# A change to a kernel

A Trainium2 kernel in raw Bass. Each change is traced through the code before it is run; then its result is given, and at the end why.

## The inputs

From the reference program:

~~~python
D_MODEL = 1024
BATCH = 1
SEQ = 1024
DEPTH = 2
N_A_LAYERS = (DEPTH + 1) // 2
N_B_LAYERS = DEPTH // 2
DEEPNORM_ALPHA = (2.0 * DEPTH) ** 0.25
DEEPNORM_BETA = (8.0 * DEPTH) ** -0.25
LN_EPS = 1e-5
RMS_EPS = 1e-5
GLA_HEADS = 4
GLA_DK_TOTAL = D_MODEL // 2
GLA_DV_TOTAL = D_MODEL
GLA_DK = GLA_DK_TOTAL // GLA_HEADS
GLA_DV = GLA_DV_TOTAL // GLA_HEADS
GLA_GATE_RANK = 16
GLA_GATE_TAU = 16.0
GLA_CHUNK = 64
GLA_IN = 2 * GLA_DK_TOTAL + 2 * GLA_DV_TOTAL + GLA_GATE_RANK
SWA_GROUPS = ((128, 1), (512, 4), (2048, 16))
SWA_N_GROUPS = len(SWA_GROUPS)
SWA_HEAD_DIM = 128
SWA_Q_HEADS = 8
SWA_KV_HEADS = 2
SWA_REP = SWA_Q_HEADS // SWA_KV_HEADS
SWA_OUT = SWA_Q_HEADS * SWA_HEAD_DIM
SWA_Q_TOTAL = SWA_N_GROUPS * SWA_OUT
SWA_IN = SWA_Q_TOTAL + SWA_OUT
SWA_KV_HALF = SWA_N_GROUPS * SWA_KV_HEADS * SWA_HEAD_DIM
SWA_KV_TOTAL = 2 * SWA_KV_HALF
SWA_BLOCK = 128
ROPE_THETA = 10000.0
N_MIXERS = 2
RMS_EPS_2 = 1e-6
Q_BLOCK = 128
MAX_POS_OFFSET = 4096
DA_HEADS = 8
def setup_inputs(seed=0):
    out = dict(first_inputs(seed))
    for name, value in second_inputs(seed + 1).items():
        if name != "x":
            out[name + "_2"] = value
    return out
def setup_inputs(seed=0):
    import zlib
    import numpy as np
    out = dict(_drawn_inputs(seed))
    spreads = {}
    factors = {'gla_w_a2': 2.706,
     'gla_b_a2': 6.492,
     'gla_norm_g': 8.0,
     'norm_g0_2': 6.451,
     'lam_q1_2': 7.681,
     'lam_k1_2': 5.957,
     'lam_q2_2': 5.891,
     'lam_k2_2': 8.0,
     'subln_g_2': 6.041,
     'ada_b1_2': 5.0,
     'norm_g1_2': 8.0,
     'q_a_norm_g_2': 8.0,
     'kv_a_norm_g_2': 8.0,
     'final_norm_g_2': 2.965}
    for name, (base, spread) in spreads.items():
        noise = np.random.default_rng([zlib.crc32(name.encode()), seed]).standard_normal(out[name].shape)
        drawn = base * np.exp(spread * noise) if base else spread * noise
        out[name] = __import__('jax').numpy.asarray(drawn.astype(out[name].dtype))
    for name, factor in factors.items():
        out[name] = (out[name] * factor).astype(out[name].dtype)
    return out
~~~

## The kernel

This version passes the check below. Parts that the changes do not touch are left out, as marked.

~~~python
import math
from collections import namedtuple
from contextlib import ExitStack
import numpy as np
import concourse.bass as bass
from concourse import mybir
F32 = mybir.dt.float32
F32R = mybir.dt.float32r
I32 = mybir.dt.int32
ALU = mybir.AluOpType
ACT = mybir.ActivationFunctionType
AX = mybir.AxisListType
P = 128
S = 1024
D = 1024
KT = D // P
NT = S // P
HALF = 512
# ... lines 19 to 22 left out
GLA_HEADS, GLA_DK, GLA_DV, CHUNK, GLA_RANK, GLA_TAU = 4, 128, 256, 64, 16, 16.0
# ... lines 24 to 26 left out
DA_HEADS, DA_QK = 8, 64
MLA_HEADS, MLA_Q_LORA, MLA_KV_LORA, MLA_NOPE, MLA_ROPE = 8, 384, 256, 128, 64
LAMBDA_INIT = 0.8 - 0.6 * math.exp(-0.3 * 0)
SLOTS = dict(gate=2, gla=6 * GLA_HEADS, out0=8, swa=SWA_KV * (6 + 16), out1=8, da=4 * DA_HEADS, out2=8,
# ... lines 31 to 35 left out
N_SLOTS = _n
# ... lines 37 to 55 left out
def weight_stream(nc, g, block, name, per=2):
    lo, hi = FIRST[name] + 4, min(FIRST[name] + SLOTS[name] + 4, N_SLOTS)
# ... lines 58 to 78 left out
def split_slots(nc, pool, g, name):
    lo, hi = FIRST[name] + 2, min(FIRST[name] + SLOTS[name] + 2, N_SLOTS)
# ... lines 81 to 84 left out
def project_half(nc, g, dst, u, half, x_hi, x_lo, k_tiles=range(KT), first_block=0, signal=None):
    n = len(k_tiles)
    for j, k in enumerate(k_tiles):
        w_hi = g.w_hi[:, u, (first_block + j) * P:(first_block + j + 1) * P]
        w_lo = g.w_lo[:, u, (first_block + j) * P:(first_block + j + 1) * P]
        cols = slice(half * HALF, (half + 1) * HALF)
        nc.tensor.matmul(dst, w_hi, x_hi[:, k, cols], start=(j == 0), stop=False)
        nc.tensor.matmul(dst, w_hi, x_lo[:, k, cols], start=False, stop=False)
        mm = nc.tensor.matmul(dst, w_lo, x_hi[:, k, cols], start=False, stop=(j == n - 1))
    if signal is not None:
        mm.then_inc(signal, 1)
    return mm
# ... lines 97 to 101 left out
    s0 = FIRST["gate"]
# ... lines 103 to 172 left out
def gla_phase(nc, g):
    s0 = FIRST["gla"]
    N_ROWS = 48
    with ExitStack() as ctx:
        sb = lambda n, shape, dt=F32: ctx.enter_context(nc.sbuf_tensor(n, shape, dt))
        q_t, k_t, v_t = sb("gla_q", [P, S]), sb("gla_k", [P, S]), sb("gla_v_t", [P, S])
# ... lines 179 to 200 left out
        at = g.at
# ... lines 202 to 217 left out
        def _(pe):
# ... lines 219 to 236 left out
            def head(h, last):
# ... lines 238 to 452 left out
        def _(dve):
# ... lines 454 to 495 left out
            for h in range(GLA_HEADS):
# ... lines 497 to 539 left out
                last = b.rearrange("p o (n w) -> p (o n) w", w=CHUNK)
# ... lines 541 to 582 left out
def out_phase(nc, g, idx):
    s0 = FIRST[f"out{idx}"]
# ... lines 585 to 587 left out
    with ExitStack() as ctx:
        sb = lambda n, shape, dt=F32: ctx.enter_context(nc.sbuf_tensor(f"out{idx}_" + n, shape, dt))
        own_hi, own_lo = sb("w_hi", [P, KT - 2, S], F32R), sb("w_lo", [P, KT - 2, S], F32R)
        sq, tmp = sb("squares", [P, 2, HALF]), sb("scaled", [P, 2, HALF])
        acc = sb("sum", [P, 2, HALF])
        rs = sb("rstd", [P, 1 + both, HALF])
# ... lines 594 to 602 left out
        at, t = g.at, g.o_t
        residual = g.x_t if idx == 0 else g.x_res
        cols = (slice(0, HALF), slice(HALF, S))
        bank = lambda b: at[:, b * HALF:(b + 1) * HALF]
# ... lines 607 to 648 left out
        def _(pool):
            def split(slot, hi, lo):
                u = slot % 2
                pool.wait_ge(g.raw_full[u], 16 * (slot // 2 + 1))
                pool.sem_inc(g.split_begun, 1)
                nc.gpsimd.tensor_scalar(hi, g.w_raw[:, u, :], 1.0, 0.0, ALU.mult, ALU.add)
                pool.drain()
                nc.gpsimd.tensor_tensor(lo, g.w_raw[:, u, :], hi, ALU.subtract).then_inc(g.w_ready, 1)
                pool.drain()
                pool.sem_inc(g.raw_free, 1)
# ... lines 659 to 943 left out
def swa_phase(nc, g):
    s0 = FIRST["swa"]
    HEADS = SWA_HEADS // SWA_KV
    PER_KV = 6 + 4 * HEADS
    G = len(SWA_GROUPS)
    STEPS = [(gr, range(t, t + n)) for gr in range(G) for n in [4 if gr == 2 else 2] for t in range(0, NT, n)]
    N = len(STEPS)
    LAST_OF = [max(i for i in range(N) if STEPS[i][0] == gr) + 1 for gr in range(G)]
    ROPES = G + G * HEADS
    with ExitStack() as ctx:
        sb = lambda n, shape, dt=F32: ctx.enter_context(nc.sbuf_tensor(n, shape, dt))
        keys, vals, qs = sb("swa_k", [P, G, S]), sb("swa_v", [P, G, NT, P]), sb("swa_q", [P, G, S])
        swp = sb("swa_swapped", [P, 2, S])
        pb, pt = sb("swa_p", [P, N, HALF]), sb("swa_p_t", [P, 2, 4, P])
        cos, sin, band, blocks = g.swa_cos, g.swa_sin, g.swa_band, g.swa_blocks
        nm, den, fac = (sb("swa_" + n, [P, G * NT]) for n in ("neg_max", "den", "factors"))
# ... lines 960 to 969 left out
        bank = lambda b: g.at[:, b * HALF:(b + 1) * HALF]
        out = g.at[:, S:2 * S]
        cols = (slice(0, HALF), slice(HALF, S))
# ... lines 973 to 998 left out
        def _(sp):
# ... lines 1000 to 1006 left out
            def head(kv, hh, h, nxt):
# ... lines 1008 to 1034 left out
        def _(pool):
# ... lines 1036 to 1051 left out
            def head(kv, hh, h, nxt):
                z = kv * PER_KV + 9
                nz = hh * G + (kv * (G + ROPES) + 9)
                split_slot(nc, pool, g, s0 + z + 2, hh * 4)
                if nxt:
                    for j in range(G):
                        if j == 1:
                            pool.wait_ge(m.total_ready, h + 1)
                        split_slot(nc, pool, g, s0 + z + 3 + j, hh * 4)
                        if j == 1:
                            pool.wait_ge(m.p_ready, h * N + N)
                        rope(nxt, j, nz + j)
            sequence(pool, alone, head)
        @block.tensor
        def _(pe):
# ... lines 1067 to 1108 left out
            def head(kv, hh, h, nxt):
# ... lines 1110 to 1119 left out
                def scores(i):
                    gr, ts = STEPS[i]
                    d = SWA_STRIDE[gr]
                    if ts[0] == 0:
                        pe.wait_ge(m.rope_ready, hh * G + (kv * ROPES + G + gr + 1))
                    pe.wait_ge(m.sm_done, h * N + (i + 1))
                    w = HALF // len(ts)
                    for j, t in enumerate(ts):
                        q = residue_tile(qs[:, gr, :], d, t)
                        if t == 0 and w == 2 * P:
                            nc.tensor.matmul(bank(i % 2)[:, 0:P], q, keys[:, gr, 0:P], start=True, stop=True)
                            mm = nc.tensor.matmul(bank(i % 2)[:, P:2 * P], q, keys[:, gr, 0:P], start=True, stop=True)
                        else:
                            mm = nc.tensor.matmul(bank(i % 2)[:, j * w:(j + 1) * w], q, keys[:, gr, (t + 1) * P - w:(t + 1) * P],
                                                  start=True, stop=True)
                    mm.then_inc(m.s_done, 1)
                def turn_p(i):
                    pe.wait_ge(m.p_ready, h * N + (i + 1))
                    pe.wait_ge(m.pt_evac, h * N + (i + 1))
                    for j, (t, kt, col) in enumerate(parts(i)):
                        mm = nc.tensor.transpose(turn(i % 2)[:, j * P:(j + 1) * P], pb[:, i, col:col + P], g.ident[:, :])
                    mm.then_inc(m.t_done, 1)
# ... lines 1142 to 1180 left out
        def _(act):
# ... lines 1182 to 1215 left out
            def head(kv, hh, h, nxt):
# ... lines 1217 to 1273 left out
        def _(dve):
# ... lines 1275 to 1293 left out
            def head(kv, hh, h, nxt):
# ... lines 1295 to 1377 left out
def da_phase(nc, g):
    s0 = FIRST["da"]
    SCALE = DA_QK ** -0.5
    L, HEADS = 4, DA_HEADS
    with ExitStack() as ctx:
        sb = lambda n, shape, dt=F32: ctx.enter_context(nc.sbuf_tensor("da_" + n, shape, dt))
        own = (slice(0, DA_QK), slice(DA_QK, P))
        cols = (slice(0, HALF), slice(HALF, S))
        q_hi, q_lo, k_hi, k_lo = (sb(n, [P, 2, S], F32R) for n in ("q_hi", "q_lo", "k_hi", "k_lo"))
        v = sb("v", [P, 2, NT, P])
        raw, swp = sb("raw", [P, 2, S]), sb("swapped", [P, 2, S])
        p, p1, pt = sb("p", [P, 2, S]), sb("p_second", [P, S]), sb("p_t", [P, NT, P])
        o, rs = sb("o", [P, HALF]), sb("o_rstd", [P, HALF])
        lam_in, prod, dots = sb("lambda_vectors", [P, 4, DA_QK]), sb("lambda_products", [P, 2, DA_QK]), sb("lambda_dots", [P, 2])
        nm, den, rd = sb("neg_max", [P, 4]), sb("den", [P, 4]), sb("rden", [P, 4])
        v_t = swp[:, 0, :]
# ... lines 1394 to 1398 left out
        bank = lambda c, half: g.at[:, c * S + half * HALF:c * S + (half + 1) * HALF]
# ... lines 1400 to 1404 left out
        def heads(engine, head):
            head(0, 0, True, False)
            with engine.Fori(0, (HEADS - 2) // 2) as i:
                head(i * 2 + 1, 1, False, False)
                head(i * 2 + 2, 0, False, False)
            head(HEADS - 1, 1, False, True)
# ... lines 1411 to 1451 left out
        def _(pe):
# ... lines 1453 to 1477 left out
            def scores(h, u, n):
                if n == 0:
                    pe.wait_ge(m.lo_ready, h * 2 + 4)
                pe.wait_ge(m.exps, h * (2 * NT) + (2 * n + 1))
                tile = slice(n * P, (n + 1) * P)
                for half in range(2):
                    for c in range(2):
                        nc.tensor.matmul(bank(c, half), q_hi[own[c], u, tile], k_hi[own[c], u, cols[half]], start=True, stop=False)
                    for c in range(2):
                        nc.tensor.matmul(bank(c, half), q_lo[own[c], u, tile], k_hi[own[c], u, cols[half]], start=False, stop=False)
                    for c in range(2):
                        mm = nc.tensor.matmul(bank(c, half), q_hi[own[c], u, tile], k_lo[own[c], u, cols[half]], start=False, stop=True)
                mm.then_inc(m.s_done, 1)
            def turn_p(h, n, j):
                if j == 0:
                    pe.wait_ge(m.p_ready, h * NT + (n + 1))
                pe.wait_ge(m.t_evac, h * (2 * NT) + (2 * n + j + 1))
                for t in range(4 * j, 4 * j + 4):
                    mm = nc.tensor.transpose(turn_bank[:, (t % 4) * P:(t % 4 + 1) * P], p[:, n % 2, t * P:(t + 1) * P], g.ident[:, :])
                mm.then_inc(m.t_done, 1)
            def output(h, u, n):
                pe.wait_ge(m.t_evac, h * (2 * NT) + (2 * n + 3))
                if n == 0:
                    pe.wait_ge(m.v_ready, h * 2 + 2)
                if n % 4 == 0:
                    pe.wait_ge(m.o_evac, h * 2 + (n // 4 + 1))
                for t in range(NT):
                    mm = nc.tensor.matmul(out_bank[:, (n % 4) * P:(n % 4 + 1) * P], v[:, u, t, :], pt[:, t, :],
                                          start=(t == 0), stop=(t == NT - 1))
                mm.then_inc(m.pv_done, 1)
# ... lines 1508 to 1510 left out
            def head(h, u, first, last):
# ... lines 1512 to 1550 left out
        def _(act):
# ... lines 1552 to 1556 left out
            nc.scalar.activation(dots[:, :], dots[:, :], ACT.Exp).then_inc(m.exp_ready, 1)
            def take(hh, e):
# ... lines 1559 to 1561 left out
                else:
                    act.wait_ge(g.slot_done, hh * L + (s0 + l + 1))
                if l < 2:
                    if half == 0:
                        act.wait_ge(m.lo_ready, hh * 2 + (l + 1))
                    nc.scalar.copy(raw[:, l, cols[half]], proj(half)).then_inc(m.j_act, 1)
                elif l == 2:
                    if half == 0:
                        act.wait_ge(m.rope_ready, hh * 2 + 1)
                    nc.scalar.copy(v_t[:, cols[half]], proj(half)).then_inc(m.j_act, 1)
                else:
                    nc.scalar.activation(g.o_t[:, bass.ds(hh, 1), cols[half]], proj(half), ACT.Tanh, scale=0.5).then_inc(m.th_ready, 1)
            def high(hh, u, l):
                act.wait_ge(m.rope_ready, hh * 2 + (l + 1))
                dst, scale = ((q_hi, SCALE), (k_hi, 1.0))[l]
                nc.scalar.activation(dst[:, u, :], raw[:, l, :], ACT.Copy, scale=scale).then_inc(m.hi_ready, 1)
            def take_values(hh, u, j):
                act.wait_ge(m.vt_done, hh * 2 + (j + 1))
                nc.scalar.copy(v[:, u, 4 * j:4 * j + 4, :].rearrange("p t d -> p (t d)"), turn_bank).then_inc(m.v_ready, 1)
            def take_p(h, n, j):
                act.wait_ge(m.t_done, h * (2 * NT) + (2 * n + j + 1))
                if j == 0:
                    act.wait_ge(m.pv_done, h * NT + (n + 1))
                nc.scalar.copy(pt[:, 4 * j:4 * j + 4, :].rearrange("p t d -> p (t d)"), turn_bank).then_inc(m.t_evac, 1)
            def exp(h, n, c):
                col = 2 * (n % 2) + c
                act.wait_ge(m.nm_ready, h * (2 * NT) + (2 * n + c + 1))
                nc.scalar.activation(p1[:, :] if c else p[:, n % 2, :], map_banks(c), ACT.Exp, bias=nm[:, col:col + 1],
                                     accum_out=den[:, col:col + 1]).then_inc(m.exps, 1)
            def take_o(h, half, first):
                act.wait_ge(m.pv_done, h * NT + (4 * half + 5))
                if not (first and half == 0):
                    act.wait_ge(m.final, h * 2 + half)
                nc.scalar.activation(rs[:, :], out_bank, ACT.Square).then_inc(m.sq_ready, 1)
                nc.scalar.copy(o[:, :], out_bank).then_inc(m.o_evac, 1)
            def rstd(h, half):
                act.wait_ge(m.ss_done, h * 2 + (half + 1))
                nc.scalar.activation(rs[:, :], turn_bank, ACT.Ln, scale=1.0 / P, bias=vec(g, "eps2")).then_inc(m.ss_taken, 1)
                act.drain()
                nc.scalar.activation(rs[:, :], rs[:, :], ACT.Exp, scale=-0.5).then_inc(m.rs_ready, 1)
            def head(h, u, first, last):
                for n in range(NT):
                    if n == 0:
                        take(h, 7)
                    elif not last:
                        take(h + 1, n - 1)
                    if n == 1 and not first:
                        rstd(h - 1, 1)
                    if n == 4:
                        rstd(h, 0)
                    if n in (6, 7) and not last:
                        take_values(h + 1, 1 - u, n - 6)
                    nxt = (h, n + 1) if n < NT - 1 else None if last else (h + 1, 0)
                    take_p(h, n, 0)
                    if nxt:
                        exp(*nxt, 0)
                    take_p(h, n, 1)
                    if nxt:
                        exp(*nxt, 1)
                    if n in (4, 5) and not last:
                        high(h + 1, 1 - u, n - 4)
                    if n == 3:
                        take_o(h, 0, first)
                    if n == NT - 1:
                        take_o(h, 1, first)
# ... lines 1627 to 1640 left out
        def _(dve):
            dve.sem_inc(m.j_dve, 2)
            dve.sem_inc(m.lo_ready, 2)
# ... lines 1644 to 1649 left out
            nc.vector.tensor_tensor(g.neg_lambda[:, :], dots[:, 1:2], dots[:, 0:1], ALU.subtract)
            dve.drain()
            nc.vector.tensor_scalar(g.neg_lambda[:, :], g.neg_lambda[:, :], LAMBDA_INIT, None, ALU.subtract)
            nc.vector.tensor_scalar(g.subln[:, :], vec(g, "subln"), 1.0 - LAMBDA_INIT, None, ALU.mult)
            dve.drain()
            def low(hh, u, l):
                dve.wait_ge(m.hi_ready, hh * 2 + (l + 1))
                dst, hi, scale = ((q_lo, q_hi, SCALE), (k_lo, k_hi, 1.0))[l]
                nc.vector.scalar_tensor_tensor(out=dst[:, u, :], in0=raw[:, l, :], scalar=scale, in1=hi[:, u, :], op0=ALU.mult, op1=ALU.subtract)\
                    .then_inc(m.lo_ready, 1)
            def gate(hh, half):
                dve.wait_ge(m.th_ready, hh * 2 + (half + 1))
                nc.vector.scalar_tensor_tensor(out=o_half(hh, half), in0=o_half(hh, half), scalar=1.0, in1=proj(half), op0=ALU.add, op1=ALU.mult)\
                    .then_inc(m.j_dve, 1)
            def negative_max(h, n, c):
                col = 2 * (n % 2) + c
                if c == 0:
                    dve.wait_ge(m.s_done, h * NT + (n + 1))
                nc.vector.tensor_reduce(nm[:, col:col + 1], map_banks(c), AX.X, ALU.max, negate=True).then_inc(m.nm_ready, 1)
            def combine(h, n):
                b = n % 2
                dve.wait_ge(m.exps, h * (2 * NT) + (2 * n + 3))
                nc.vector.reciprocal(rd[:, 2 * b:2 * b + 2], den[:, 2 * b:2 * b + 2])
                dve.drain()
                nc.vector.tensor_tensor(rd[:, 2 * b + 1:2 * b + 2], rd[:, 2 * b + 1:2 * b + 2], g.neg_lambda[:, :], ALU.mult)
                nc.vector.tensor_scalar(p[:, b, :], p[:, b, :], rd[:, 2 * b:2 * b + 1], None, ALU.mult)
                dve.drain()
                nc.vector.scalar_tensor_tensor(out=p[:, b, :], in0=p1[:, :], scalar=rd[:, 2 * b + 1:2 * b + 2],
                                               in1=p[:, b, :], op0=ALU.mult, op1=ALU.add).then_inc(m.p_ready, 1)
            def final(h, half):
                dve.wait_ge(m.rs_ready, h * 2 + (half + 1))
                nc.vector.scalar_tensor_tensor(out=o[:, :], in0=o[:, :], scalar=g.subln[:, :], in1=rs[:, :], op0=ALU.mult, op1=ALU.mult)
                dve.drain()
                nc.vector.tensor_tensor(o_half(h, half), o_half(h, half), o[:, :], ALU.mult).then_inc(m.final, 1)
            def head(h, u, first, last):
                for n in range(NT):
                    if n == 0:
                        gate(h, 1)
                    if n == NT - 1 and not last:
                        gate(h + 1, 0)
                    nxt = (h, n + 1) if n < NT - 1 else None if last else (h + 1, 0)
                    if nxt:
                        negative_max(*nxt, 0)
                        negative_max(*nxt, 1)
                    if n in (5, 6) and not last:
                        low(h + 1, 1 - u, n - 5)
                    if n == 2 and not first:
                        final(h - 1, 1)
                    if n == 5:
                        final(h, 0)
                    if nxt:
                        combine(*nxt)
            low(0, 0, 0)
            low(0, 0, 1)
            gate(0, 0)
            negative_max(0, 0, 0)
            negative_max(0, 0, 1)
            combine(0, 0)
            heads(dve, head)
            final(HEADS - 1, 1)
            dve.drain()
def mla_in_phase(nc, g):
    s0 = FIRST["mla_in"]
    N_Q, N_KV = MLA_Q_LORA // P, MLA_KV_LORA // P
# ... lines 1714 to 1722 stand in the diff
        @block.sync
        def _(sp):
            weight_stream(nc, g, block, "mla_in")(sp)
        @block.gpsimd
        def _(pool):
            with pool.Fori(0, 3) as i:
                for u in range(2):
                    split_slot(nc, pool, g, s0 + 2 + u, i * 2)
            pool.wait_ge(m.swapped, 1)
            nc.gpsimd.tensor_tensor(swp[:, :], swp[:, :], g.sin[:, :], ALU.mult).then_inc(m.turned, 1)
            with pool.Fori(0, 4) as i:
                for u in range(2):
                    split_slot(nc, pool, g, s0 + 8 + u, i * 2)
        @block.tensor
        def _(pe):
            def square_sums(l):
                base = 0 if l < N_Q else S
                pe.wait_ge(m.evac, l + 1)
                for half in range(2):
                    c = slice(half * HALF, (half + 1) * HALF)
                    mm = nc.tensor.matmul(at[:, base + half * HALF:base + (half + 1) * HALF], g.ones[:, :], sq[:, l % 2, c],
                                          start=l in (0, N_Q), stop=l in (N_Q - 1, N_L - 1))
                mm.then_inc(m.ss_done, 1)
            for l in range(1, N_L + 1):
                pe.wait_ge(g.w_ready, s0 + l + 1)
                if l >= 2:
                    pe.wait_ge(m.evac, l - 1)
                for half in range(2):
                    project_half(nc, g, g.pj[:, l % 2, half * HALF:(half + 1) * HALF], l % 2, half, g.x_hi, g.x_lo,
# ... lines 1752 to 1759 stand in the diff
                    pe.wait_ge(m.gate_done, i * 2 + (u + 1))
                    for half in range(2):
                        project_half(nc, g, g.pj[:, u, half * HALF:(half + 1) * HALF], u, half, g.x_hi, g.x_lo,
                                     signal=g.slot_done if half else None)
        @block.scalar
        def _(act):
            def rstd(j, n):
                act.wait_ge(m.ss_done, (N_Q, N_L)[j])
                nc.scalar.activation(rs[:, j, :], at[:, j * S:(j + 1) * S], ACT.Ln, scale=1.0 / (n * P), bias=vec(g, "eps2"))
                act.drain()
                nc.scalar.activation(rs[:, j, :], rs[:, j, :], ACT.Exp, scale=-0.5).then_inc(m.rs_ready, 1)
            for l in range(N_L):
                act.wait_ge(g.slot_done, s0 + l + 1)
                nc.scalar.copy(raw[:, l, :], g.pj[:, l % 2, :])
                if l >= 2:
                    act.wait_ge(m.ss_done, l - 1)
                nc.scalar.activation(sq[:, l % 2, :], g.pj[:, l % 2, :], ACT.Square).then_inc(m.evac, 1)
            act.wait_ge(g.slot_done, s0 + N_L + 1)
            swap_halves(nc, swp[:, :], g.pj[:, N_L % 2, :]).then_inc(m.swapped, 1)
            rstd(0, N_Q)
# ... lines 1780 to 1798 stand in the diff
            for l in range(N_L):
                if l in (0, N_Q):
                    dve.wait_ge(m.rs_ready, 1 if l == 0 else 2)
                gain = vec(g, "q_a_norm", l) if l < N_Q else vec(g, "kv_a_norm", l - N_Q)
                nc.vector.scalar_tensor_tensor(out=raw[:, l, :], in0=raw[:, l, :], scalar=gain, in1=rs[:, int(l >= N_Q), :],
# ... lines 1804 to 1818 stand in the diff
    N_Q, N_KV = MLA_Q_LORA // P, MLA_KV_LORA // P
# ... lines 1820 to 1839 stand in the diff
        @block.gpsimd
        def _(pool):
            for j in range(PAIRS):
                if j % 2 == 0:
                    split_slot(nc, pool, g, s0 + 2 + j // 2, 0)
                pool.wait_ge(m.swapped, j + 1)
                nc.gpsimd.tensor_tensor(swp[:, j % 2, :], swp[:, j % 2, :], g.sin[:, :], ALU.mult).then_inc(m.turned, 1)
            with pool.Fori(0, PAIRS) as i:
                for u in range(2):
# ... lines 1849 to 1993 stand in the diff
        @block.sync
        def _(sp):
            for u in range(2):
                sp.wait_ge(g.raw_full[u], 16 * (last // 2))
def build(nc, d, stop=None):
    g = Program(d)
    ctx = ExitStack()
    with ctx:
        sb = lambda n, shape, dt=F32: ctx.enter_context(nc.sbuf_tensor(n, shape, dt))
        sem = lambda n: ctx.enter_context(nc.semaphore(n))
        g.x_hi, g.x_lo = sb("x_hi", [P, KT, S], F32R), sb("x_lo", [P, KT, S], F32R)
        g.w_hi, g.w_lo = sb("w_hi", [P, 2, S], F32R), sb("w_lo", [P, 2, S], F32R)
        g.w_raw = sb("w_raw", [P, 2, S])
        g.o_t = sb("o_t", [P, KT, S])
        g.vecs, g.ident, g.ones = sb("vecs", [P, N_VECS]), sb("ident", [P, P]), sb("ones", [P, P])
        g.mod = sb("modulation", [P, 48])
        g.pj = ctx.enter_context(nc.psum_tensor("pj", [P, 2, S], F32))
        g.at = ctx.enter_context(nc.psum_tensor("at", [P, 2 * S], F32))
        g.raw_full = [sem("raw_full0"), sem("raw_full1")]
        g.raw_free, g.split_begun, g.w_ready, g.slot_done = (sem(n) for n in ("raw_free", "split_begun", "w_ready", "slot_done"))
# ... lines 2014 to 2017 left out
        with ExitStack() as gla:
            g.b = gla.enter_context(nc.sbuf_tensor("gate_cumsum", [P, GLA_HEADS, S], F32))
            g.level_mask = gla.enter_context(nc.sbuf_tensor("level_mask", [P, len(LEVELS) + 1, P], F32))
# ... lines 2021 to 2026 left out
        with ExitStack() as swa:
            own = lambda n, width: swa.enter_context(nc.sbuf_tensor(n, [P, width], F32))
            g.swa_cos, g.swa_sin, g.swa_band, g.swa_blocks = own("swa_cos", S), own("swa_sin", S), own("swa_band", 6 * P), own("swa_blocks", P)
# ... lines 2030 to 2035 left out
        g.cos, g.sin = sb("rope_cos", [P, S]), sb("rope_sin", [P, S])
        out_phase(nc, g, 1)
        if stop == "out1":
            return drain_stream(nc, g, "out1")
        nc.clear_and_free_semaphores(sorted(set(free) - set(nc.free_semaphores)))
        nc.all_engine_barrier()
        g.neg_lambda, g.subln = sb("neg_lambda", [P, 1]), sb("subln_scaled", [P, 1])
        da_phase(nc, g)
        if stop == "da":
            return drain_stream(nc, g, "da")
        out_phase(nc, g, 2)
# ... lines 2047 to 2054 stand in the diff
def slots_of(w):
    c = w.shape[1]
    return w.reshape(KT, P, c // P, P).transpose(2, 1, 0, 3).reshape(c // P, P, KT * P)
def layout(inputs):
    a = {n: np.asarray(v) for n, v in inputs.items()}
    f = np.float32
    slots = np.zeros((N_SLOTS, P, D), f)
    w = a["gla_w_in"][0]
    hk, hv = GLA_HEADS * GLA_DK, GLA_HEADS * GLA_DV
    gate = np.zeros((D, P), f)
    gate[:, :GLA_RANK] = w[:, 2 * hk + 2 * hv:]
    slots[0] = slots_of(gate)[0]
    slots[1, :GLA_RANK, :hk] = a["gla_w_a2"][0]
    q, k, v, z = (slots_of(w[:, i:j]) for i, j in ((0, hk), (hk, 2 * hk), (2 * hk, 2 * hk + hv), (2 * hk + hv, 2 * hk + 2 * hv)))
    at = FIRST["gla"]
# ... lines 2070 to 2076 left out
    at = FIRST["swa"]
# ... lines 2078 to 2089 left out
    w, n_l, at = a["w_in1_2"], MLA_Q_LORA + MLA_KV_LORA, FIRST["mla_in"]
    k_pe = w[:, n_l:n_l + MLA_ROPE]
    slots[at:at + 14] = np.concatenate([slots_of(w[:, :n_l]), slots_of(np.concatenate([k_pe, k_pe], 1)), slots_of(w[:, n_l + MLA_ROPE:])])
    w_q = a["w_q_b_2"].reshape(3, P, MLA_HEADS, MLA_NOPE + MLA_ROPE)
    w_kv = a["w_kv_b_2"].reshape(2, P, MLA_HEADS, 2, P)
    at = FIRST["mla"]
# ... lines 2096 to 2098 left out
    for h in range(MLA_HEADS):
# ... lines 2100 to 2102 left out
    half = P // 2
    inv = (f(10000.0) ** (-(np.arange(half, dtype=f) * f(2.0)) / f(P))).astype(f)
    ang = (np.arange(S, dtype=f)[None, :] * inv[:, None]).astype(f)
    cos, sin = np.cos(ang).astype(f), np.sin(ang).astype(f)
# ... lines 2107 to 2158 left out
~~~

## The check

Each version is built for the chip and then run in the instruction-level simulator with its race detector on. The run must end, and the outputs must be finite and agree with the reference within bounds. A version can fail by a data race, a semaphore race, a deadlock, NaN or inf, wrong values, a read of memory that it has not written, or a refusal by the build. The simulator fills memory that was never written with NaN and refuses most reads of bytes that still belong to an earlier tile.

## Change 1, to the kernel above

~~~diff
--- before.py
+++ after.py
@@ -1714,9 +1714,10 @@
     N_L = N_Q + N_KV
     with ExitStack() as ctx:
         sb = lambda n, shape, dt=F32: ctx.enter_context(nc.sbuf_tensor("mla_" + n, shape, dt))
-        raw, sq, rs = sb("latents", [P, N_L, S]), sb("latent_squares", [P, 2, S]), sb("latent_rstd", [P, 2, S])
+        sq, rs = sb("latent_squares", [P, 2, S]), sb("latent_rstd", [P, 2, S])
+        raw = g.o_t[:, KT - N_L:KT, :]
         rot, swp = sb("pe_cosined", [P, S]), sb("pe_swapped", [P, S])
-        names = "evac ss_done rs_ready swapped cosined turned th_ready gate_done normed hi_ready pe_rotated pe_hi_ready".split()
+        names = "evac ss_done rs_ready swapped turned th_ready gate_done normed hi_ready pe_rotated pe_hi_ready".split()
         m = semaphores(nc, "mla_in_", names)
         block = ctx.enter_context(nc.Block())
         at = g.at
@@ -1752,8 +1753,6 @@
                                  signal=g.slot_done if half else None)
                 square_sums(l - 1)
             pe.wait_ge(m.evac, N_L)
-            pe.wait_ge(m.swapped, 1)
-            pe.wait_ge(m.cosined, 1)
             with pe.Fori(0, KT // 2) as i:
                 for u in range(2):
                     pe.wait_ge(g.w_ready, i * 2 + (s0 + N_L + 2 + u))
@@ -1780,19 +1779,19 @@
             rstd(1, N_KV)
             act.wait_ge(m.pe_rotated, 1)
             nc.scalar.copy(g.k_pe_hi[:, :], rot[:, :]).then_inc(m.pe_hi_ready, 1)
+            for l in range(N_L):
+                act.wait_ge(m.normed, l + 1)
+                nc.scalar.copy(g.lat_hi[:, l, :], raw[:, l, :]).then_inc(m.hi_ready, 1)
             with act.Fori(0, KT // 2) as i:
                 for u in range(2):
                     act.wait_ge(g.slot_done, i * 2 + (s0 + N_L + 2 + u))
                     nc.scalar.activation(g.o_t[:, bass.ds(i * 2 + u, 1), :], g.pj[:, u, :], ACT.Tanh, scale=0.5).then_inc(m.th_ready, 1)
-            act.wait_ge(m.normed, N_L)
-            for l in range(N_L):
-                nc.scalar.copy(g.x_hi[:, l, :], raw[:, l, :]).then_inc(m.hi_ready, 1)
         @block.vector
         def _(dve):
-            dve.sem_inc(m.gate_done, 2)
+            dve.sem_inc(m.gate_done, 1)
             dve.wait_ge(g.slot_done, s0 + N_L + 1)
             dve.wait_ge(m.swapped, 1)
-            nc.vector.tensor_tensor(rot[:, :], g.pj[:, N_L % 2, :], g.cos[:, :], ALU.mult).then_inc(m.cosined, 1)
+            nc.vector.tensor_tensor(rot[:, :], g.pj[:, N_L % 2, :], g.cos[:, :], ALU.mult).then_inc(m.gate_done, 1)
             dve.drain()
             dve.wait_ge(m.turned, 1)
             nc.vector.tensor_tensor(rot[:, :], rot[:, :], swp[:, :], ALU.add).then_inc(m.pe_rotated, 1)
@@ -1804,15 +1803,15 @@
                                                op0=ALU.mult, op1=ALU.mult).then_inc(m.normed, 1)
             dve.wait_ge(m.pe_hi_ready, 1)
             nc.vector.tensor_tensor(g.k_pe_lo[:, :], rot[:, :], g.k_pe_hi[:, :], ALU.subtract)
+            for l in range(N_L):
+                dve.wait_ge(m.hi_ready, l + 1)
+                nc.vector.tensor_tensor(g.lat_lo[:, l, :], raw[:, l, :], g.lat_hi[:, l, :], ALU.subtract)
             with dve.Fori(0, KT // 2) as i:
                 for u in range(2):
                     dve.wait_ge(m.th_ready, i * 2 + (u + 1))
                     o = g.o_t[:, bass.ds(i * 2 + u, 1), :].rearrange("p o s -> p (o s)")
                     nc.vector.scalar_tensor_tensor(out=o, in0=o, scalar=1.0, in1=g.pj[:, u, :], op0=ALU.add, op1=ALU.mult)\
                         .then_inc(m.gate_done, 1)
-            for l in range(N_L):
-                dve.wait_ge(m.hi_ready, l + 1)
-                nc.vector.tensor_tensor(g.x_lo[:, l, :], raw[:, l, :], g.x_hi[:, l, :], ALU.subtract)
 def mla_phase(nc, g):
     s0 = FIRST["mla"]
     SCALE = (MLA_NOPE + MLA_ROPE) ** -0.5
@@ -1820,20 +1819,27 @@
     PAIRS = MLA_HEADS // 2
     with ExitStack() as ctx:
         sb = lambda n, shape, dt=F32: ctx.enter_context(nc.sbuf_tensor("mla_" + n, shape, dt))
-        q_hi, q_lo, k_hi, k_lo = (sb(n, [P, S], F32R) for n in ("q_hi", "q_lo", "k_hi", "k_lo"))
-        v = sb("v", [P, NT, P])
-        swp, q_pe = sb("q_pe_swapped", [P, 2, S]), sb("q_pe", [P, PAIRS, S])
-        pe_both = sb("q_pe_hi_lo", [P, 2, S], F32R)
+        q_hi, q_lo, k_hi, k_lo = (g.x_hi[:, j, :] for j in range(4))
+        pe_both = g.x_lo
+        p, pt = sb("p", [P, 2, S]), sb("p_t", [P, 2, S])
+        v, v_t = sb("v", [P, NT, P]), sb("v_t", [P, S])
+        swp, q_pe = p, pt
         own = (slice(0, MLA_ROPE), slice(MLA_ROPE, P))
-        p, pt = sb("p", [P, 2, S]), sb("p_t", [P, 2, NT, P])
-        v_t = p[:, 0, :]
         mx, nm, den, rd = sb("max", [P, 2]), sb("neg_max", [P, 2]), sb("den", [P, 2]), sb("rden", [P, 2])
-        names = ("swapped cosined turned pe_ready pe_hi_ready pair_ready hi_ready lo_ready proj_done vt_done vt_copied v_ready s_done nm_ready exps p_ready "
+        names = ("swapped cosined turned pe_ready pe_hi_ready hi_ready lo_ready proj_done vt_done vt_copied v_ready s_done nm_ready exps p_ready "
                  "t_done pt_evac pv_done o_taken").split()
         m = semaphores(nc, "mla_", names)
         block = ctx.enter_context(nc.Block())
         at = g.at
+        cols = (slice(0, HALF), slice(HALF, S))
+        q_bank, k_bank, v_bank, out = at[:, 0:S], at[:, S:2 * S], g.pj[:, 0, :], g.pj[:, 1, :]
         pe_banks = (g.pj[:, 0, :], g.pj[:, 1, :], at[:, 0:S], at[:, S:2 * S])
+        def heads(engine, head):
+            with engine.Fori(0, PAIRS - 1) as i:
+                head(i, 0, False)
+                head(i, 1, False)
+            head(PAIRS - 1, 0, False)
+            head(PAIRS - 1, 1, True)
         @block.sync
         def _(sp):
             weight_stream(nc, g, block, "mla")(sp)
@@ -1849,145 +1855,187 @@
                     split_slot(nc, pool, g, s0 + 4 + u, i * 2)
         @block.tensor
         def _(pe):
+            def project(bank, u, k_tiles, first_block, signal):
+                for half in range(2):
+                    project_half(nc, g, bank[:, cols[half]], u, half, g.lat_hi, g.lat_lo, k_tiles, first_block, signal=signal if half else None)
+            def project_q(u):
+                project(q_bank, u, range(N_Q), 0, m.proj_done)
+            def project_k(u):
+                project(k_bank, u, range(N_Q, N_Q + N_KV), N_Q, m.proj_done)
+            def project_v(u):
+                project(v_bank, u, range(N_Q, N_Q + N_KV), N_Q + N_KV, g.slot_done)
             for j in range(PAIRS):
                 if j % 2 == 0:
                     pe.wait_ge(g.w_ready, s0 + j // 2 + 1)
-                for half in range(2):
-                    project_half(nc, g, pe_banks[j][:, half * HALF:(half + 1) * HALF], j // 2, half, g.x_hi, g.x_lo,
-                                 range(N_Q), N_Q * (j % 2), signal=m.proj_done if half and j % 2 == 0 else g.slot_done if half else None)
-            pe.wait_ge(m.swapped, PAIRS)
-            pe.wait_ge(m.cosined, PAIRS)
-            with pe.Fori(0, PAIRS) as i:
-                for u in range(2):
-                    h = i * 2 + u
-                    pe.wait_ge(g.w_ready, h + (s0 + 3))
-                    pe.wait_ge(m.pt_evac, h * NT + 1)
+                project(pe_banks[j], j // 2, range(N_Q), N_Q * (j % 2), g.slot_done if j % 2 else m.proj_done)
+            pe.wait_ge(g.w_ready, s0 + 3)
+            pe.wait_ge(m.swapped, 3)
+            pe.wait_ge(m.cosined, 3)
+            project_q(0)
+            pe.wait_ge(m.swapped, 4)
+            pe.wait_ge(m.cosined, 4)
+            project_k(0)
+            project_v(0)
+            def head(i, u, last):
+                h = i * 2 + u
+                def scores(n):
+                    if n == 0:
+                        pe.wait_ge(m.lo_ready, h + 1)
+                    elif n >= 2:
+                        pe.wait_ge(m.exps, h * NT + (n - 1))
+                    tile = slice(n * P, (n + 1) * P)
                     for half in range(2):
-                        project_half(nc, g, g.pj[:, 0, half * HALF:(half + 1) * HALF], u, half, g.x_hi, g.x_lo,
-                                     range(N_Q), 0, signal=m.proj_done if half else None)
-                    pe.wait_ge(m.o_taken, h + 1)
-                    for half in range(2):
-                        project_half(nc, g, g.pj[:, 1, half * HALF:(half + 1) * HALF], u, half, g.x_hi, g.x_lo,
-                                     range(N_Q, N_Q + N_KV), N_Q, signal=m.proj_done if half else None)
-                    for half in range(2):
-                        project_half(nc, g, at[:, half * HALF:(half + 1) * HALF], u, half, g.x_hi, g.x_lo,
-                                     range(N_Q, N_Q + N_KV), N_Q + N_KV, signal=g.slot_done if half else None)
+                        c = cols[half]
+                        dst = at[:, (n % 2) * S:(n % 2 + 1) * S][:, c]
+                        nc.tensor.matmul(dst, q_hi[:, tile], k_hi[:, c], start=True, stop=False)
+                        nc.tensor.matmul(dst, q_hi[:, tile], k_lo[:, c], start=False, stop=False)
+                        nc.tensor.matmul(dst, q_lo[:, tile], k_hi[:, c], start=False, stop=False)
+                        q_rot = pe_both[:, h, tile]
+                        nc.tensor.matmul(dst, q_rot, g.k_pe_hi[:, c], start=False, stop=False)
+                        mm = nc.tensor.matmul(dst, q_rot, g.k_pe_lo[:, c], start=False, stop=True)
+                    mm.then_inc(m.s_done, 1)
+                def turn_v():
                     pe.wait_ge(m.vt_copied, h + 1)
                     for t in range(NT):
-                        mm = nc.tensor.transpose(at[:, S + t * P:S + (t + 1) * P], v_t[:, t * P:(t + 1) * P], g.ident[:, :])
+                        mm = nc.tensor.transpose(v_bank[:, t * P:(t + 1) * P], v_t[:, t * P:(t + 1) * P], g.ident[:, :])
                     mm.then_inc(m.vt_done, 1)
-                    for n in range(NT + 2):
-                        if n < NT:
-                            if n == 0:
-                                pe.wait_ge(m.lo_ready, h + 1)
-                                pe.wait_ge(m.pair_ready, i + 1)
-                            elif n == 1:
-                                pe.wait_ge(m.v_ready, h + 1)
-                            else:
-                                pe.wait_ge(m.exps, h * NT + (n - 1))
-                            for half in range(2):
-                                cols = slice(half * HALF, (half + 1) * HALF)
-                                dst = at[:, (n % 2) * S + half * HALF:(n % 2) * S + (half + 1) * HALF]
-                                tile = slice(n * P, (n + 1) * P)
-                                nc.tensor.matmul(dst, q_hi[:, tile], k_hi[:, cols], start=True, stop=False)
-                                nc.tensor.matmul(dst, q_hi[:, tile], k_lo[:, cols], start=False, stop=False)
-                                nc.tensor.matmul(dst, q_lo[:, tile], k_hi[:, cols], start=False, stop=False)
-                                nc.tensor.matmul(dst, pe_both[:, u, tile], g.k_pe_hi[:, cols], start=False, stop=False)
-                                mm = nc.tensor.matmul(dst, pe_both[:, u, tile], g.k_pe_lo[:, cols], start=False, stop=True)
-                            mm.then_inc(m.s_done, 1)
-                        if n >= 2:
-                            pe.wait_ge(m.pt_evac, h * NT + n)
-                            for t in range(NT):
-                                mm = nc.tensor.matmul(g.pj[:, 1, (n - 2) * P:(n - 1) * P], v[:, t, :], pt[:, n % 2, t, :],
-                                                      start=(t == 0), stop=(t == NT - 1))
-                            mm.then_inc(m.pv_done, 1)
-                        if 1 <= n <= NT:
-                            pe.wait_ge(m.p_ready, h * NT + n)
-                            if n >= 2:
-                                pe.wait_ge(m.pt_evac, h * NT + n)
-                            for t in range(NT):
-                                mm = nc.tensor.transpose(g.pj[:, 0, t * P:(t + 1) * P], p[:, (n - 1) % 2, t * P:(t + 1) * P], g.ident[:, :])
-                            mm.then_inc(m.t_done, 1)
+                def turn_p(n):
+                    pe.wait_ge(m.p_ready, h * NT + (n + 1))
+                    if n == 0:
+                        pe.wait_ge(m.v_ready, h + 1)
+                    else:
+                        pe.wait_ge(m.pt_evac, h * NT + n)
+                    for t in range(NT):
+                        mm = nc.tensor.transpose(g.pj[:, 0, t * P:(t + 1) * P], p[:, n % 2, t * P:(t + 1) * P], g.ident[:, :])
+                    mm.then_inc(m.t_done, 1)
+                def output(n):
+                    pe.wait_ge(m.pt_evac, h * NT + (n + 1))
+                    if n == 0:
+                        pe.wait_ge(m.o_taken, h + 1)
+                    for t in range(NT):
+                        mm = nc.tensor.matmul(out[:, n * P:(n + 1) * P], v[:, t, :], pt[:, n % 2, t * P:(t + 1) * P],
+                                              start=(t == 0), stop=(t == NT - 1))
+                    mm.then_inc(m.pv_done, 1)
+                scores(0)
+                turn_v()
+                scores(1)
+                turn_p(0)
+                for n in range(2, NT):
+                    scores(n)
+                    output(n - 2)
+                    turn_p(n - 1)
+                if not last:
+                    pe.wait_ge(g.w_ready, h + (s0 + 4))
+                    pe.wait_ge(m.exps, h * NT + (NT - 1))
+                    project_q(1 - u)
+                output(NT - 2)
+                turn_p(NT - 1)
+                if not last:
+                    pe.wait_ge(m.exps, h * NT + NT)
+                    project_k(1 - u)
+                output(NT - 1)
+                if not last:
+                    project_v(1 - u)
+            for h in range(MLA_HEADS):
+                head(h // 2, h % 2, h == MLA_HEADS - 1)
         @block.scalar
         def _(act):
-            act.sem_inc(m.pt_evac, 1)
+            def split_pair(j):
+                act.wait_ge(m.pe_ready, j + 1)
+                for c in range(2):
+                    hi = nc.scalar.copy(pe_both[own[c], 2 * j + c, :], q_pe[own[c], j % 2, :])
+                hi.then_inc(m.pe_hi_ready, 1)
             for j in range(PAIRS):
                 if j % 2 == 0:
                     act.wait_ge(m.proj_done, j // 2 + 1)
                 else:
                     act.wait_ge(g.slot_done, s0 + j // 2 + 1)
                 if j >= 2:
-                    act.wait_ge(m.pe_ready, j - 1)
+                    split_pair(j - 2)
                 swap_halves(nc, swp[:, j % 2, :], pe_banks[j]).then_inc(m.swapped, 1)
-            act.wait_ge(m.pe_ready, PAIRS)
-            with act.Fori(0, PAIRS) as i:
-                for u in range(2):
-                    h = i * 2 + u
-                    if u == 0:
-                        for c in range(2):
-                            hi = nc.scalar.copy(pe_both[own[c], c, :], q_pe[own[c], bass.ds(i, 1), :].rearrange("p o s -> p (o s)"))
-                        hi.then_inc(m.pe_hi_ready, 1)
-                    act.wait_ge(m.proj_done, h * 2 + (2 + 1))
-                    nc.scalar.copy(q_hi[:, :], g.pj[:, 0, :]).then_inc(m.hi_ready, 1)
-                    act.wait_ge(m.proj_done, h * 2 + (2 + 2))
-                    nc.scalar.copy(k_hi[:, :], g.pj[:, 1, :]).then_inc(m.hi_ready, 1)
-                    act.wait_ge(g.slot_done, h + (s0 + 3))
-                    nc.scalar.copy(v_t, at[:, 0:S]).then_inc(m.vt_copied, 1)
-                    act.wait_ge(m.vt_done, h + 1)
-                    nc.scalar.copy(v[:, :, :].rearrange("p t d -> p (t d)"), at[:, S:2 * S]).then_inc(m.v_ready, 1)
-                    for n in range(NT + 1):
-                        if n < NT:
-                            b = n % 2
-                            if n >= 2:
-                                act.wait_ge(m.t_done, h * NT + (n - 1))
-                            act.wait_ge(m.nm_ready, h * NT + (n + 1))
-                            nc.scalar.activation(p[:, b, :], at[:, b * S:(b + 1) * S], ACT.Exp, bias=nm[:, b:b + 1],
-                                                 scale=SCALE, accum_out=den[:, b:b + 1]).then_inc(m.exps, 1)
-                        if n >= 1:
-                            act.wait_ge(m.t_done, h * NT + n)
-                            if n >= 3:
-                                act.wait_ge(m.pv_done, h * NT + (n - 2))
-                            nc.scalar.copy(pt[:, (n - 1) % 2, :, :].rearrange("p t d -> p (t d)"), g.pj[:, 0, :]).then_inc(m.pt_evac, 1)
+            split_pair(2)
+            split_pair(3)
+            def take_q(h):
+                act.wait_ge(m.proj_done, h * 2 + (2 + 1))
+                nc.scalar.copy(q_hi, q_bank).then_inc(m.hi_ready, 1)
+            def take_kv(h):
+                act.wait_ge(m.proj_done, h * 2 + (2 + 2))
+                nc.scalar.copy(k_hi, k_bank).then_inc(m.hi_ready, 1)
+                act.wait_ge(g.slot_done, h + (s0 + 3))
+                nc.scalar.copy(v_t[:, :], v_bank).then_inc(m.vt_copied, 1)
+            def head(i, u, last):
+                h = i * 2 + u
+                for n in range(NT + 1):
+                    if n < NT:
+                        b = n % 2
+                        if n >= 2:
+                            act.wait_ge(m.t_done, h * NT + (n - 1))
+                        act.wait_ge(m.nm_ready, h * NT + (n + 1))
+                        nc.scalar.activation(p[:, b, :], at[:, b * S:(b + 1) * S], ACT.Exp, bias=nm[:, b:b + 1],
+                                             scale=SCALE, accum_out=den[:, b:b + 1]).then_inc(m.exps, 1)
+                        if n == 0:
+                            act.wait_ge(m.vt_done, h + 1)
+                            nc.scalar.copy(v[:, :, :].rearrange("p t d -> p (t d)"), v_bank).then_inc(m.v_ready, 1)
+                    elif not last:
+                        take_q(h + 1)
+                    if n >= 1:
+                        act.wait_ge(m.t_done, h * NT + n)
+                        if n >= 3:
+                            act.wait_ge(m.pv_done, h * NT + (n - 2))
+                        nc.scalar.copy(pt[:, (n - 1) % 2, :], g.pj[:, 0, :]).then_inc(m.pt_evac, 1)
+                if not last:
+                    take_kv(h + 1)
+            take_q(0)
+            take_kv(0)
+            heads(act, head)
         @block.vector
         def _(dve):
             dve.sem_inc(m.o_taken, 1)
+            def lower_pair(j):
+                dve.wait_ge(m.pe_hi_ready, j + 1)
+                for c in range(2):
+                    nc.vector.tensor_tensor(pe_both[own[1 - c], 2 * j + c, :], q_pe[own[c], j % 2, :], pe_both[own[c], 2 * j + c, :], ALU.subtract)
             for j in range(PAIRS):
+                if j >= 2:
+                    lower_pair(j - 2)
                 dve.wait_ge(m.swapped, j + 1)
-                nc.vector.tensor_tensor(q_pe[:, j, :], pe_banks[j], g.cos[:, :], ALU.mult).then_inc(m.cosined, 1)
+                nc.vector.tensor_tensor(q_pe[:, j % 2, :], pe_banks[j], g.cos[:, :], ALU.mult).then_inc(m.cosined, 1)
                 dve.drain()
                 dve.wait_ge(m.turned, j + 1)
-                nc.vector.tensor_tensor(q_pe[:, j, :], q_pe[:, j, :], swp[:, j % 2, :], ALU.add).then_inc(m.pe_ready, 1)
-            dve.drain()
-            with dve.Fori(0, PAIRS) as i:
-                for u in range(2):
-                    h = i * 2 + u
-                    if u == 0:
-                        dve.wait_ge(m.pe_hi_ready, i + 1)
-                        for c in range(2):
-                            lo = nc.vector.tensor_tensor(pe_both[own[1 - c], c, :], q_pe[own[c], bass.ds(i, 1), :].rearrange("p o s -> p (o s)"),
-                                                         pe_both[own[c], c, :], ALU.subtract)
-                        lo.then_inc(m.pair_ready, 1)
-                    dve.wait_ge(m.hi_ready, h * 2 + 1)
-                    nc.vector.tensor_tensor(q_lo[:, :], g.pj[:, 0, :], q_hi[:, :], ALU.subtract)
-                    dve.wait_ge(m.hi_ready, h * 2 + 2)
-                    nc.vector.tensor_tensor(k_lo[:, :], g.pj[:, 1, :], k_hi[:, :], ALU.subtract).then_inc(m.lo_ready, 1)
-                    for n in range(NT + 1):
-                        if n >= 1:
-                            b = (n - 1) % 2
-                            dve.wait_ge(m.exps, h * NT + n)
-                            nc.vector.reciprocal(rd[:, b:b + 1], den[:, b:b + 1])
-                            dve.drain()
-                            nc.vector.tensor_scalar(p[:, b, :], p[:, b, :], rd[:, b:b + 1], None, ALU.mult).then_inc(m.p_ready, 1)
-                        if n < NT:
-                            b = n % 2
-                            dve.wait_ge(m.s_done, h * NT + (n + 1))
-                            nc.vector.tensor_reduce(mx[:, b:b + 1], at[:, b * S:(b + 1) * S], AX.X, ALU.max)
-                            dve.drain()
-                            nc.vector.tensor_scalar(nm[:, b:b + 1], mx[:, b:b + 1], -SCALE, None, ALU.mult).then_inc(m.nm_ready, 1)
-                    dve.wait_ge(m.pv_done, h * NT + NT)
-                    o_h = g.o_t[:, bass.ds(h, 1), :].rearrange("p o s -> p (o s)")
-                    nc.vector.tensor_tensor(o_h, o_h, g.pj[:, 1, :], ALU.mult).then_inc(m.o_taken, 1)
-                    dve.drain()
+                nc.vector.tensor_tensor(q_pe[:, j % 2, :], q_pe[:, j % 2, :], swp[:, j % 2, :], ALU.add).then_inc(m.pe_ready, 1)
+            lower_pair(2)
+            lower_pair(3)
+            def lower_q(h):
+                dve.wait_ge(m.hi_ready, h * 2 + 1)
+                nc.vector.tensor_tensor(q_lo, q_bank, q_hi, ALU.subtract)
+            def lower_k(h):
+                dve.wait_ge(m.hi_ready, h * 2 + 2)
+                nc.vector.tensor_tensor(k_lo, k_bank, k_hi, ALU.subtract).then_inc(m.lo_ready, 1)
+            def head(i, u, last):
+                h = i * 2 + u
+                for n in range(NT + 1):
+                    if n >= 1:
+                        b = (n - 1) % 2
+                        dve.wait_ge(m.exps, h * NT + n)
+                        nc.vector.reciprocal(rd[:, b:b + 1], den[:, b:b + 1])
+                        dve.drain()
+                        nc.vector.tensor_scalar(p[:, b, :], p[:, b, :], rd[:, b:b + 1], None, ALU.mult).then_inc(m.p_ready, 1)
+                    if n < NT:
+                        b = n % 2
+                        dve.wait_ge(m.s_done, h * NT + (n + 1))
+                        nc.vector.tensor_reduce(mx[:, b:b + 1], at[:, b * S:(b + 1) * S], AX.X, ALU.max)
+                        dve.drain()
+                        nc.vector.tensor_scalar(nm[:, b:b + 1], mx[:, b:b + 1], -SCALE, None, ALU.mult).then_inc(m.nm_ready, 1)
+                if not last:
+                    lower_q(h + 1)
+                    lower_k(h + 1)
+                dve.wait_ge(m.pv_done, h * NT + NT)
+                o_h = g.o_t[:, bass.ds(h, 1), :].rearrange("p o s -> p (o s)")
+                nc.vector.tensor_tensor(o_h, o_h, out, ALU.mult).then_inc(m.o_taken, 1)
+                dve.drain()
+            lower_q(0)
+            lower_k(0)
+            heads(dve, head)
 def drain_stream(nc, g, name):
     last = min((FIRST[name] + SLOTS[name] if name else 0) + 4, N_SLOTS)
     with nc.Block() as block:
@@ -2047,8 +2095,10 @@
         if stop == "out2":
             return drain_stream(nc, g, "out2")
         g.k_pe_hi, g.k_pe_lo = sb("mla_k_pe_hi", [P, S], F32R), sb("mla_k_pe_lo", [P, S], F32R)
-        mla_in_phase(nc, g)
-        mla_phase(nc, g)
+        with ExitStack() as mla:
+            g.lat_hi, g.lat_lo = (mla.enter_context(nc.sbuf_tensor(n, [P, 5, S], F32R)) for n in ("mla_latents_hi", "mla_latents_lo"))
+            mla_in_phase(nc, g)
+            mla_phase(nc, g)
         if stop == "mla":
             return drain_stream(nc, g, "mla")
         out_phase(nc, g, 3)
~~~

### Trace

1. Hunks.
- 1714: `raw` becomes `g.o_t[:, 3:8, :]` (KT 8, N_L 5); `cosined` leaves `mla_in`.
- 1752: PE drops its `swapped` and `cosined` waits.
- 1780, 1804: latent splits go to `lat_hi`/`lat_lo`, before the gate loops; `gate_done` is seeded 1 and raised by the `rot` multiply.
- 1820: q/k hi/lo are `x_hi[:, 0..3]`, `pe_both` is `x_lo`, `swp` is `p`, `q_pe` is `pt`, `v_t` is new; q in `at[0:S]`, k in `at[S:2S]`, v in `pj[0]`, `out` is `pj[1]`.
- 1849: next-head projections move into the head; the `pt_evac` seed and `pair_ready` go; all pairs are split up front.
- 2047: `lat_hi`, `lat_lo`, [128, 5, 1024] F32R.

2. Space per partition. Printed long-lived tensors: x 65536, w 24576, `o_t` 32768, ident/ones 1024, mod 192, cos/sin 8192, 8, `k_pe` 8192: 140488. Latents add 40960; either MLA phase adds 24576 (plus 32): 206056. `vecs` and lines 2014 to 2017 are not sized. The passing `da_phase` holds 132296 plus more than 79000 printed bytes, above 211000, so the new peak lies below one that fits.

3. Dropped PE waits in `mla_in`. Gate trip k waits `gate_done` ≥ k+1. k=0 writes `pj[0]`, last read for l=4, closed by `pe.wait_ge(m.evac, N_L)`. k=1 writes `pj[1]`, the k_pe projection; value 2 comes from the `rot` multiply, which sits behind `dve.wait_ge(m.swapped, 1)`, so both readers have finished. k=2 needs 3, gate op 0; k=7 needs 8, gate op 5. Counts agree.

4. Can Tanh overwrite a live latent? k=0..2 write `o_t[0..2]`, outside `raw`. k=3 writes `raw[0]` after `slot_done` of a projection that waited `gate_done` ≥ 4, meaning gate ops 0 and 1. These follow all five `lat_lo` subtracts on VectorE, whose queue the Trainium skill ("PSUM — Partial Sum Buffer") calls strict FIFO; the last subtract waited `hi_ready` 5, covering ACT's reads too. Reads of `raw[l]` follow `normed` l+1 (ACT) and `hi_ready` l+1 (DVE). No cycle: `normed` needs `rs_ready`, `pe_hi_ready` needs `pe_rotated`, both earlier in ACT's stream. The ordering between phases rests on `nc.Block()`, whose code is not printed.

5. MLA prologue, PE. `proj_done`: j0→1, j2→2, q(0)→3, k(0)→4; `slot_done`: s0+1, s0+2, v(0)→s0+3. `take_q(0)` waits 3, `take_kv(0)` waits 4 and s0+3. `project_q(0)` overwrites `pe_banks[2]` after `swapped`/`cosined` 3; k and v overwrite `pe_banks[3]` and `pe_banks[0]` after 4. All five `lat` rows were written in `mla_in`.

6. Two-slot `swp` and `q_pe`. At j=2 ACT runs `split_pair(0)` (waits `pe_ready` 1, so the add has read `swp[0]`), then rewrites `swp[0]`. DVE runs `lower_pair(0)` after `pe_hi_ready` 1, then rewrites `q_pe[0]`; ACT's read is closed by that wait. Does the cos multiply overtake `lower_pair`'s reads of `q_pe[0]`, with no drain between? It is a write after read on one FIFO engine. Further, c=1 reads from partition 64 while `g.cos` starts at 0; by the model in the Trainium skill ("VectorE: DVE Perf Modes") such an instruction is held until earlier Vector instructions finish. Both inputs of each subtract start at `own[c]`, so that page's hang case does not arise. Rows 0..7 of `pe_both` get both halves: hi at `own[c]`, lo at `own[1-c]`. `lo_ready` 1 is raised after `lower_pair(3)`, replacing `pair_ready`; the first writes of `p` (after `nm_ready` 1) and `pt` (after `t_done` 1) descend from it.

7. Head h, banks, with base 8h.
- `scores(0)`, `scores(1)` overwrite q and k banks after `lo_ready` h+1, raised by `lower_k`, behind `lower_q` and both `hi_ready` waits.
- `turn_v` writes `pj[0]` after `vt_copied` h+1; `turn_p(0)` after `v_ready` h+1.
- Unseeded `pt_evac`: copy of tile t gives base+t+1. `turn_p(1)` waits base+1, `turn_p(7)` base+7; `output(0)` base+1, `output(7)` base+8. Each is the needed copy.
- `output(0)` waits `o_taken` h+1: the seed for h=0 (`pj[1]` released by `cosined` 4), else head h−1's multiply.
- `project_q` waits `exps` base+7 (tile 6, `at[0:S]`); `project_k` base+8 (tile 7); `project_v` follows the `pt_evac` base+8 wait in `output(7)`.
- Groups in `out` run one after another on separate columns, each opened by `start=(t == 0)`.
- While DVE reads `pj[1]`, PE writes `pj[0]`; while DVE reads the q bank, ACT reads the k bank or `pj[0]`. No bank is shared.

8. SBUF reuse across heads. The Trainium skill ("TensorE: Matmul & The Clock Gate") states that matmuls complete in program order. So `proj_done` 2(h+1)+3 follows `scores(7)`, freeing `q_hi`, `k_hi` and, through `hi_ready`, the lo tiles. `v_t` is rewritten after `slot_done`, behind `turn_v`; `v` after `vt_done` h+2, behind `output(7)`. `p[0]`, `p[1]` at n=0,1 follow ACT's earlier wait for `t_done` base+8. `pt` at n=1,2 follows a `t_done` issued after the previous `output(7)`; n≥3 waits `pv_done` base+n−2, the reader of tile n−3. `nm[b]` follows `exps`, `den[b]` follows `t_done`.

9. Deadlock at the seam, h=0. PE `turn_p(6)` needs `p_ready` 7, `pt_evac` 6. ACT n=7: exp(7), copy of tile 6 (`t_done` 7, `pv_done` 5). PE `project_q` needs `exps` 7 and `w_ready` s0+4, split by Pool at j=2. ACT `take_q(1)` waits `proj_done` 5, now available; PE `output(6)`, `turn_p(7)` with `p_ready` 8 from DVE n=8. ACT copies tile 7; PE `project_k`→6, `output(7)`, `project_v`→s0+4. DVE `lower_q(1)` waits `hi_ready` 3, `lower_k(1)` 4, then `pv_done` 8. All are met. At n=0 ACT waits `vt_done`, whose `vt_copied` it raised earlier. For h=6 `w_ready` s0+10 names slot s0+9, whose buffer is released by head 5's `slot_done` s0+8; `split_slot`'s body is left out. At h=7 no projection or take occurs; `heads` covers 0..5 in the loop, then 6 and 7, matching PE's eight unrolled heads.

10. Operands. `x_hi`, `x_lo`, `lat_*` are F32R SBUF for all score and projection matmuls; `pt[:, n % 2, t*P:(t+1)*P]` matches the [128, 2, 1024] shape; each Vector op has at most one PSUM input; Pool's own multiply touches only `swp` and `sin`. The body of `out_phase` 3 is left out; it takes its residual from `g.x_res`, as printed.

11. Weighing. No printed line yields a certain fault. The riskiest new access is Tanh into `o_t[3]` over `raw[0]`, closed by `pe.wait_ge(m.gate_done, i * 2 + (u + 1))`; next is the undrained rewrite of `q_pe` in step 6, which a strict detector might flag. The version is expected to pass.

Verdict before the run: it passes the check (chance of passing: 76 in 100).

### Result

The version failed with a data race.

~~~text
RaceCondition: Single-core race (core 0)
WRITE(mla_p_t) without proper synchronization with prior op READ(mla_p_t) which is DVE instruction #1639, but this WRITE is only synchronized with DVE instructions through #1637.
Prior Instruction I-16947 : DVE TensorTensor wait:S[mla_pe_hi_ready]>=1 out=[dt.float32r@x_lo_set+524288:[[8192, 64], [1, 1024]]] in=[dt.float32@mla_p_t_set:[[2048, 64], [1, 1024]], dt.float32r@x_lo_set:[[8192, 64], [1, 1024]]] op=AluOpType.subtract 
Current Instruction I-16950 : DVE TensorTensor wait:S[mla_swapped]>=3 out=[dt.float32@mla_p_t_set:[[2048, 128], [1, 1024]]] in=[dt.float32@at_set:[[2048, 128], [1, 1024]], dt.float32@rope_cos_set:[[1024, 128], [1, 1024]]] op=AluOpType.mult  update:S[mla_cosined]++1
~~~

## Trying a fix

Step 6 of the trace asked about exactly this pair and excused it as a write after read on one FIFO engine. DVE #1639 is the c=0 subtract of `lower_pair(0)`, reading `q_pe[0]` in `mla_p_t`; the j=2 cosine multiply rewrites it, synchronized only through #1637. A drain must separate them, also at j=3.

~~~diff
--- before.py
+++ after.py
@@ -1999,4 +1999,5 @@
                 if j >= 2:
                     lower_pair(j - 2)
+                    dve.drain()
                 dve.wait_ge(m.swapped, j + 1)
                 nc.vector.tensor_tensor(q_pe[:, j % 2, :], pe_banks[j], g.cos[:, :], ALU.mult).then_inc(m.cosined, 1)
~~~

The drain finishes both subtracts of `lower_pair(j - 2)` before the multiply rewrites that slot, for j=2 and j=3. Later pairs are not followed by a DVE rewrite of `q_pe`. It changes no count, space or wait, so it cannot close a cycle. The remaining risk is a second race that this early stop hid, in the head loop or its seams; recounting the printed waits there found none. Chance of passing: 88 in 100.

The patched version passed the check.

The run confirms that the undrained rewrite was the fault the check stopped on and that none shows behind it; the patched version was not run on a chip. "A drain must separate them" is too strong: a wait on a count raised by the subtract would also serve. The patch cures the fault by adding the missing order in the code itself. By the held-instruction model the multiply would wait for both subtracts even without the drain, so by that model the drain gives up no overlap on a chip.

## Why change 1 failed

The rule comes from the message: a VectorE write over bytes that an earlier VectorE instruction reads needs a semaphore or a drain, and queue order is not credited. Before the change `q_pe` had one slot per pair, written only in the prologue, so nothing overwrote a slot after a subtract read it.

Message and skill page disagree: the model in the Trainium skill ("VectorE: DVE Perf Modes") holds this multiply, because the c=1 subtract reads from partition 64 and `g.cos` from 0. By that model only the checker objects; no vendor document backs it, and the chip case is not run.

The trace in hindsight. Step 6 asked the right question and dismissed it: "It is a write after read on one FIFO engine", next to the held-instruction model. It assumed that queue order, or a model of chip behaviour, counts as synchronisation for the race detector. Strict FIFO describes the queue, and the page cited for the model measures reads after writes, not this order. Listing what orders the j=2 multiply after `lower_pair(0)` would have given only `dve.wait_ge(m.swapped, j + 1)`, which traces back to `pe_ready` 1, before the subtracts, with no `dve.drain()` between.

Step 11 is false in "No printed line yields a certain fault": the missing edge is in the code on every schedule. It ranked the pair second, as something "a strict detector might flag". Its first risk, Tanh into `o_t[3]`, stands unchanged in the patched version and drew no report. The byte sums of step 2 (140488, 206056) recount correctly.

To carry over. When a change lets a VectorE write refill bytes that an earlier VectorE instruction reads, as by cutting a buffer to `j % 2` slots, look for a drain between them or a semaphore chain back to VectorE that starts at an increment on that read or on a later VectorE compute instruction. For such a pair, queue order and the held-instruction model do not satisfy the race detector.
